# A change to a kernel

A Trainium2 kernel in Tile for eight cores. Each change is traced through the code before it is run; then its result is given, and at the end why.

## The inputs

From the reference program:

~~~python
D_MODEL = 1024
BATCH = 1
SEQ = 1024
DEPTH = 2
BLOCK = 128
N_META = 16
PAD = BLOCK - N_META
EPS = 1e-6
HEAD_DIM = 64
SWA_HEADS = 8
SWA_KV_HEADS = 2
SWA_GROUP = SWA_HEADS // SWA_KV_HEADS
WINDOW = 128
SB_HEADS = 4
SB_SUB = 64
GLA_HEADS = 4
GLA_DK = 32
GLA_DV = 64
GLA_GATE_RANK = 16
GLA_TAU = 16.0
GLA_CHUNK = 16
SWA_WIDTH = SWA_HEADS * HEAD_DIM
SB_WIDTH = SB_HEADS * HEAD_DIM
GLA_WIDTH = GLA_HEADS * GLA_DV
MIX_WIDTH = SWA_WIDTH + SB_WIDTH + GLA_WIDTH
SWA_KV_WIDTH = SWA_KV_HEADS * HEAD_DIM
GLA_K_WIDTH = GLA_HEADS * GLA_DK
IN_COLS = (SWA_WIDTH + 2 * SWA_KV_WIDTH) + 3 * SB_WIDTH + (2 * GLA_K_WIDTH + GLA_WIDTH + GLA_GATE_RANK + GLA_WIDTH)
PEER_HEADS = 8
N_KEYS = 64
N_EXPERTS = N_KEYS * N_KEYS
PEER_DK = 256
PEER_HALF = PEER_DK // 2
PEER_TOPK = 16
kernel_name = "hymba_swa_stickbreak_gla_peer"
_drawn_inputs = setup_float32
def setup_float32(seed: int = 0) -> dict:
    key = jax.random.key(0)
    ks = jax.random.split(key, 18)
    nrm = jax.random.normal
    f32 = jnp.float32
    return {
        "x": nrm(ks[0], (BATCH, SEQ, D_MODEL), f32),
        "meta_tokens": nrm(ks[1], (N_META, D_MODEL), f32),
        "attn_norm": 1.0 + 0.02 * nrm(ks[2], (DEPTH, D_MODEL), f32),
        "w_in": nrm(ks[3], (DEPTH, D_MODEL, IN_COLS), f32) * D_MODEL ** -0.5,
        "attn_sinks": 0.5 * nrm(ks[4], (DEPTH, SWA_HEADS), f32),
        "gla_gate_w2": nrm(ks[5], (DEPTH, GLA_GATE_RANK, GLA_K_WIDTH), f32) * GLA_GATE_RANK ** -0.5,
        "gla_gate_b": 0.1 * nrm(ks[6], (DEPTH, GLA_K_WIDTH), f32),
        "swa_out_norm": 1.0 + 0.02 * nrm(ks[7], (DEPTH, SWA_WIDTH), f32),
        "sb_out_norm": 1.0 + 0.02 * nrm(ks[8], (DEPTH, SB_WIDTH), f32),
        "gla_out_norm": 1.0 + 0.02 * nrm(ks[9], (DEPTH, GLA_WIDTH), f32),
        "w_out": nrm(ks[10], (DEPTH, MIX_WIDTH, D_MODEL), f32) * MIX_WIDTH ** -0.5,
        "ffn_norm": 1.0 + 0.02 * nrm(ks[11], (DEPTH, D_MODEL), f32),
        "peer_w_q": nrm(ks[12], (DEPTH, D_MODEL, PEER_HEADS * PEER_DK), f32) * D_MODEL ** -0.5,
        "peer_sub_keys": nrm(ks[13], (DEPTH, PEER_HEADS, 2, N_KEYS, PEER_HALF), f32) * PEER_HALF ** -0.5,
        "peer_u": nrm(ks[14], (DEPTH, N_EXPERTS, D_MODEL), f32) * D_MODEL ** -0.5,
        "peer_v": nrm(ks[15], (DEPTH, N_EXPERTS, D_MODEL), f32) * PEER_TOPK ** -0.5,
        "final_norm": 1.0 + 0.02 * nrm(ks[16], (D_MODEL,), f32),
    }
def setup_float32(seed=0):
    import zlib
    import numpy as np
    out = dict(_drawn_inputs(seed))
    spreads = {}
    factors = {'attn_sinks': 64.0,
     'gla_gate_b': 2.862,
     'swa_out_norm': 9.594,
     'sb_out_norm': 11.098,
     'gla_out_norm': 18.236,
     'ffn_norm': 10.199,
     'final_norm': 23.303}
    for name, (base, spread) in spreads.items():
        noise = np.random.default_rng([zlib.crc32(name.encode()), seed]).standard_normal(out[name].shape)
        drawn = base * np.exp(spread * noise) if base else spread * noise
        out[name] = __import__('jax').numpy.asarray(drawn.astype(out[name].dtype))
    for name, factor in factors.items():
        out[name] = (out[name] * factor).astype(out[name].dtype)
    return out
def setup_inputs():
    return {k: jnp.asarray(v).astype(jnp.bfloat16) for k, v in setup_float32(0).items()}
~~~

## The kernel

This version passes the check below. Parts that the changes do not touch are left out, as marked.

~~~python
import numpy as np
import ml_dtypes
import concourse.bass as bass
import concourse.tile as tile
from concourse import mybir
BF = mybir.dt.bfloat16
F16 = mybir.dt.float16
F32 = mybir.dt.float32
I32 = mybir.dt.int32
A = mybir.AluOpType
AF = mybir.ActivationFunctionType
AX = mybir.AxisListType
GROUP = [list(range(8))]
EPS = 1e-6
NEG = -30000.0
SLOT = 2048
RING = 12
NSTREAM = 4
def input_shard_spec():
    every = ("core_a", "core_b", "hbm")
    return {"x": (None, every, None), "peer_u": (None, every, None), "peer_v": (None, every, None), "peer_w_q": (None, None, every),
            "peer_sub_keys": (None, every, None, None, None)}
# ... lines 23 to 39 left out
def _consts():
# ... lines 41 to 46 left out
    iota128 = np.tile((p[None, :] % 32) * 128.0, (128, 1))
    iota = np.tile(p[None, :] * 1.0, (128, 1))
# ... lines 49 to 60 left out
    ci = np.tile((p % 64)[None, :64], (128, 1)).astype(np.int32)
    return cb.astype(ml_dtypes.bfloat16), cf, ci
def kernel(tc, ins, outs):
    nc = tc.nc
    V, S, G, PE = nc.vector, nc.scalar, nc.gpsimd, nc.tensor
    x, meta, out = ins["x"], ins["meta_tokens"], outs[0]
    NLSET = (AF.Ln, AF.Exp)
    phase = {"load": None, "since": [], "name": None}
    def order(a, b):
        tc.add_manual_dep(
            a.ins, b.ins.name, mybir.DependencyInfo(mybir.DependencyClass.NoSync, mybir.DependencyReason.SCHED_ONLY),
            reason="activation tables stay loaded through a phase",
        )
    def traced():
        return nc.cur_bb.bb.instructions
    def in_order(mark):
        last = {}
        for i_ in list(traced())[mark:]:
            if i_.engine not in (PE.engine, V.engine, S.engine) or "Remote" in type(i_).__name__:
                continue
            if i_.engine in last:
                tc.add_manual_dep(
                    i_, last[i_.engine],
                    mybir.DependencyInfo(mybir.DependencyClass.NoSync, mybir.DependencyReason.SCHED_ONLY),
                    reason="written order",
                )
            last[i_.engine] = i_.name
    def act_phase(name):
        p_ = S.preload_act_table_set(name)
        for q_ in phase["since"]:
            order(p_, q_)
        phase.update(load=p_, since=[], name=name)
    def act(out_, in_, func, **kw):
        i_ = S.activation(out_, in_, func, **kw)
        if func in NLSET or func in (AF.Softplus, AF.Gelu):
            order(i_, phase["load"])
            phase["since"].append(i_)
        return i_
    mm_last = [None]
    mm_wait = [None]
    def mm(o, l, r, start=True, stop=True, **k):
        i_ = PE.matmul(o, l, r, start=start, stop=stop, skip_group_check=True, **k)
        if mm_wait[0] is not None:
            order(i_, mm_wait[0])
            mm_wait[0] = None
        mm_last[0] = i_
        return i_
    mt_np, pc_np = _tables()
    cb_np, cf_np, ci_np = _consts()
    NCB = cb_np.shape[1] // 128
# ... lines 111 to 114 left out
    with (
        tc.sbuf_pool(name="c", bufs=1) as cp,
        tc.sbuf_pool(name="w", bufs=1) as wp,
        tc.sbuf_pool(name="ring", bufs=RING) as rp,
        tc.sbuf_pool(name="two", bufs=2) as tp,
        tc.psum_pool(name="pa", bufs=3) as pap,
        tc.psum_pool(name="pb", bufs=2) as pbp,
        tc.psum_pool(name="acc", bufs=1) as acp,
    ):
        SHARE = {
            "gel": "RS", "qT": "PT", "E": "P", "hg": "rg", "hgn": "rg", "yb": "sqh", "sqf": "qb2", "SW": "arg", "fo": "arg", "XN": "EV", "Yr": "EV", "xin": "P", "XZ": "PT", "EVK": "Gr", "FS": "arg", "sk": "sk", "Gs": "FQ", "vs": "spb", "FIN": "FQ",
            "C": "argq", "CF": "qE", "CI": "rc", "D": "rcx", "It": "sc", "If": "QX", "Vt": "M", "dup": "sqh", "DB": "qb",
            "Ymr": "arg", "yt": "sc", "xq": "mix", "jk": "qa",
        }
        def T(shape, dt, name, pool=None):
            return (pool or wp).tile(shape, dt, name=name, tag=SHARE.get(name, name))
        def ps(dt=F32, n=512):
            return pap.tile([128, n], dt, name="pa", tag="pa")
        def pb(dt=F32, n=512):
            return pbp.tile([128, n], dt, name="pb", tag="pb")
        def bank(tag, dt=F32, n=512):
            return acp.tile([128, n], dt, name=tag, tag=tag)
        def ring():
            return rp.tile([128, SLOT], BF, name="rs", tag="rs")
        def bc(ap, shape):
            return ap.to_broadcast(shape)
        pid = nc.sync.partition_id()
        vpid = nc.vector.partition_id()
        act_phase("natural_log_exp_and_others")
        cb = T([128, NCB, 128], BF, "cb", cp)
        xin = T([128, 1024], BF, "xin")
        xm = wp.tile([16, 1024], BF, name="xm", tag="PT")
# ... lines 147 to 153 left out
        gl = T([40, 128], BF, "gl", cp)
        gf = T([128, 3, 2, 8], F32, "gf", cp)
        cf = T([128, 8], F32, "cf", cp)
        nc.gpsimd.dma_start(out=ga[:], in_=ins["attn_norm"][:, :].rearrange("l (c p) -> (l c) p", p=128))
        nc.gpsimd.dma_start(out=cf[:], in_=cf_d[:, :])
        def spread_gains():
            pt = pb(BF, 1024)
            PE.transpose(pt[:, 0:16], ga[:], ident[0:16, 0:16])
            order(V.tensor_copy(gf[:, 0].rearrange("p l c -> p (l c)"), pt[:, 0:16]), hc)
        def spread_late_gains():
            pt = pb(BF, 1024)
            PE.transpose(pt[:, 0:40], gl[:], ident[0:40, 0:40])
            V.tensor_copy(gl3[:], pt[:, 32:40])
            V.tensor_copy(gf[:, 1].rearrange("p l c -> p (l c)"), pt[:, 0:16])
            V.tensor_copy(gf[:, 2, :, 0:4], pt[:, 16:24].rearrange("p (l c) -> p l c", l=2))
            V.tensor_copy(gf[:, 2, :, 4:6], pt[:, 24:28].rearrange("p (l c) -> p l c", l=2))
            V.tensor_copy(gf[:, 2, :, 6:8], pt[:, 28:32].rearrange("p (l c) -> p l c", l=2))
        ci = T([128, 64], I32, "ci", cp)
# ... lines 172 to 174 left out
        oneb = cf[:, 7:8]
        w2 = T([16, 2, 128], BF, "w2", cp)
# ... lines 177 to 181 left out
        def late_consts():
# ... lines 183 to 198 left out
            nc.gpsimd.dma_start(out=gl[32:40, :], in_=ins["final_norm"][:].rearrange("(c p) -> c p", p=128))
        def stream_kv(l, xg=None):
            r = []
            w = ins["w_in"][l].rearrange("(c p) n -> p c n", p=128)
# ... lines 203 to 213 left out
            return r
        def stream_rest(l, xg):
            w = ins["w_in"][l].rearrange("(c p) n -> p c n", p=128)
            def part(n, k, c0, c1, dep=None):
                r = []
                for i in range(8 // k):
                    t = ring()
                    v = t[:, 0 : k * n].rearrange("p (c n) -> p c n", c=k)
                    d = nc.sync.dma_start(out=v, in_=w[:, k * i : k * i + k, c0:c1])
                    if dep is not None:
                        after(d, dep)
                    r += [v[:, c, :] for c in range(k)]
                return r
            wsb = part(256, 8, 768, 1024, xg)
            wg = T([128, 8, 16], BF, "wg")
            with nc.allow_non_contiguous_dma(reason="gate columns"):
                d = nc.sync.dma_start(out=wg[:], in_=w[:, :, 2048:2064])
            if xg is not None:
                after(d, xg)
            return wsb, wg, part(512, 4, 0, 512, xg), lambda d: part(784, 2, 1536, 2320, d)
        def after(d, a):
            tc.add_manual_dep(
                d.ins, a.ins.name, mybir.DependencyInfo(mybir.DependencyClass.Sync, mybir.DependencyReason.DATA),
                reason="prefetch leaves the DMA engines to the exchange",
            )
        def stream_u(l, xw):
            r = []
            for i in range(2):
                t = ring()
                v = t[:].rearrange("p (j n) -> p j n", j=2)
                d = nc.sync.dma_start(out=v, in_=ins["peer_u"][l, 256 * i : 256 * i + 256, :].rearrange("(j p) n -> p j n", p=128))
                after(d, xw)
                r += [v[:, 0, :], v[:, 1, :]]
            return r
        def stream_wout(l, xs):
            r = []
            w = ins["w_out"][l]
            for i in range(4):
# ... lines 252 to 259 left out
                r += [v[:, 0, :], v[:, 1, :]]
            return r
        def load_fold(l, xw):
            t = ring()
            v = t[:].rearrange("p (c n) -> p c n", c=8)
            after(nc.sync.dma_start(out=v, in_=ins["peer_w_q"][l].rearrange("(c p) n -> p c n", p=128)), xw)
            sk = T([128, 128], BF, "sk")
            after(nc.sync.dma_start(out=sk[:], in_=ins["peer_sub_keys"][l, 0].rearrange("a n d -> (a n) d")), xw)
            return v, sk
        def fold(v, sk, held):
            WT = tp.tile([128, 2, 1024], BF, name="WT", tag="IO")
            KK = T([128, 128], BF, "KK")
            pt = ps(BF, 1024)
            PE.transpose(pt[:, 0:128], sk[:], ident)
            V.tensor_copy(KK[:], pt[:, 0:128])
            for a in range(2):
                if a:
                    yield
                pt = ps(BF, 1024)
                for c in range(8):
                    PE.transpose(pt[:, 128 * c : 128 * c + 128], v[:, c, 128 * a : 128 * a + 128], ident)
                V.tensor_copy(WT[:, a, :], pt[:])
            for q in range(2):
                yield
                if q == 0:
                    FS = held["FS"] = T([128, 1024], F16, "FS")
                pt = ps()
                for c in range(4):
                    for a in range(2):
                        o_ = 128 * c + 64 * a
                        mm(pt[:, o_ : o_ + 64], WT[:, a, 512 * q + 128 * c : 512 * q + 128 * c + 128], KK[:, 64 * a : 64 * a + 64])
                V.tensor_copy(FS[:, 512 * q : 512 * q + 512], pt[:])
        h = T([128, 8, 144], F32, "h", cp)
        wkv = stream_kv(0)
        late_consts()
        for q in range(2):
            pt = ps(BF, 1024)
            pv = pt[:, 0:576].rearrange("p (c t) -> p c t", c=4)
            for c in range(4):
# ... lines 299 to 302 left out
        def norm(l, which, TN, dst, TM=None, dst2=None):
            TM = TM or TN
            hgn = T([128, 8, 144], F32, "hgn")
            sq = T([128, 8, 144], BF, "sq")
            pt = ps()
            for q in range(2):
                hq = h[:, 4 * q : 4 * q + 4, 0:TN]
                if q:
                    V.tensor_tensor(out=sq[:, 4 * q : 4 * q + 4, 0:TN], in0=hq, in1=hq, op=A.mult)
                else:
                    act(sq[:, 4 * q : 4 * q + 4, 0:TN], hq, AF.Square)
                for c in range(4 * q, 4 * q + 4):
                    mm(pt[:, 0:TN], ones, sq[:, c, 0:TN], start=c == 0, stop=c == 7)
            for q in range(2):
                cq = slice(4 * q, 4 * q + 4)
                V.tensor_tensor(
                    out=hgn[:, cq, 0:TN], in0=h[:, cq, 0:TN], in1=bc(gf[:, which, l, cq].unsqueeze(2), [128, 4, TN]), op=A.mult,
                )
            rs = T([128, 144], F32, "rs_n")
            act(rs[:, 0:TN], pt[:, 0:TN], AF.Ln, bias=epsb, scale=1.0 / 1024)
            act(rs[:, 0:TN], rs[:, 0:TN], AF.Exp, scale=-0.5)
            for q in range(4):
                cq = slice(2 * q, 2 * q + 2)
                V.tensor_tensor(
                    out=dst[:, cq, 0:TM], in0=hgn[:, cq, 0:TM], in1=bc(rs[:, 0:TM].unsqueeze(1), [128, 2, TM]), op=A.mult,
                )
            if TM < TN:
                V.tensor_tensor(
                    out=dst2[:, :, TM:TN], in0=hgn[:, :, TM:TN], in1=bc(rs[:, TM:TN].unsqueeze(1), [128, 8, TN - TM]), op=A.mult,
                )
        xn0 = T([128, 8, 128], F16, "xn0", cp)
        G.memset(xn0[:], 0.0)
        EVS = T([128, 9, 65], F32, "EVS", cp)
        onesf = T([128, 144], F32, "onesf", cp)
        G.memset(onesf[:], 1.0)
        G.memset(onesf[:, 128:129], 0.0)
        turn = [0]
        def exchange(dst, src, **word):
            turn[0] = (turn[0] + 1) % NSTREAM
            with tc.collective(replica_groups=GROUP, shared_outs=[dst], sems=1, stream="s%d" % turn[0]) as cc:
                (recv,) = cc.sems
                inc = cc.remote_dma_broadcast_einops(dst, src, remote_sem=recv, **word)
                return cc.wait_inc(recv, inc, acquire=[dst])
        def gather(dst, src):
            return exchange(dst, src, repeat="R p f -> S p R f")
        for l in range(2):
            first = l == 0
            TQ = 144 if first else 128
            mark = len(traced())
            xn = T([128, 8, 144], F16, "xn")
            norm(l, 0, 144, xn)
            wsb, wg, wsa, later = stream_rest(l, None if first else xg)
            V.tensor_copy(xn0[:, :, 112:128], xn[:, :, 128:144])
            M = T([128, 768], BF, "M")
            EVK = T([128, 9, 256], BF, "EVK")
            EVR = T([128, 9, 512], BF, "EV")
            G.memset(EVR[:, 0, :], 0.0)
            km = T([128, 3, 16], BF, "km")
            vm = T([16, 640], BF, "vm")
            pk = ps()
            for c in range(8):
                for j, o_ in enumerate((256, 384, 0)):
                    mm(pk[:, 144 * j : 144 * j + 144], wkv[c][:, o_ : o_ + 128], xn[:, c, :], c == 0 and j == 0, c == 7)
            pkv = pk[:, 0:432].rearrange("p (j t) -> p j t", j=3)
            kvc = V.tensor_copy(M[:, 0:256].rearrange("p (j t) -> p j t", j=2), pkv[:, 0:2, 0:128])
            xk = gather(EVK[:, 1:9, :], M[:, 0:256])
            V.tensor_copy(M[:, 256:384], pkv[:, 2, 0:128])
            def vproj(dst, lhs, n):
                for c in range(8):
                    mm(dst[0:n, 0:128], lhs[:, c, 0:n], wkv[c][:, 128:256], c == 0, False)
                    mm(dst[0:n, 128:384], lhs[:, c, 0:n], wkv[c][:, 512:768], False, c == 7)
            pvv = ps()
            vproj(pvv, xn, 128)
            act(M[:, 384:768], pvv[:, 0:384], AF.Copy)
            xw = gather(EVR[:, 1:9, :], M[:, 256:768])
            V.tensor_copy(km[:], pkv[:, :, 128:144])
            V.tensor_copy(EVR[:, 0, 112:128], km[:, 2, :])
            wr = later(xw if first else xg)
            wqs, sk = load_fold(l, xw)
            us = stream_u(l, xw)
            qb = T([128, 2, 2, 144], BF, "qb")
            pqb = ps()
            for j in range(2):
                for c in range(8):
                    mm(pqb[:, TQ * j : TQ * j + TQ], wsb[c][:, 128 * j : 128 * j + 128], xn[:, c, 0:TQ], c == 0, c == 7)
            for g in range(2):
                V.tensor_scalar(
                    out=qb[:, :, g, 0:TQ], in0=pqb[:, 0 : 2 * TQ].rearrange("p (j t) -> p j t", j=2),
                    scalar1=cf[:, 4 + g : 5 + g], scalar2=0.125, op0=A.mult, op1=A.mult,
                )
            pq = ps()
            for c in range(8):
                mm(pq[0:16, 0:144], wg[:, c, :], xn[:, c, :], c == 0, c == 7)
            glr = T([16, 144], BF, "glr")
            V.tensor_copy(glr[:], pq[0:16, 0:144])
            pg = ps()
            mm(pg[:, 0:144], w2[:, l, :], glr[:])
            if first:
                order(V.tensor_scalar(out=ngb[:], in0=gb[:], scalar1=-1.0, scalar2=None, op0=A.mult), kvc)
            act_phase("softplus")
            sp_g = T([128, 144], F32, "sp_g")
            act(sp_g[:], pg[:, 0:144], AF.Softplus, bias=ngb[:, l : l + 1], scale=-1.0)
            cs = T([128, 144], F32, "cs")
            V.tensor_tensor_scan(cs[:], onesf[:], sp_g[:], 0.0, A.mult, A.add)
            spb = T([128, 9, 512], BF, "spb")
            RS = T([128, 8, 512], BF, "RS")
            def zmat(pz, b, last):
                n = 16 if b == 0 else 128
                if b == 8:
                    kb = M[:, 0:256].rearrange("p (c t) -> p c t", c=2)
                    mm(pz[:, 0:512], ident, bc(strict.unsqueeze(1), [128, 4, 128]), True, False)
                elif b == 0:
                    kb = km[:, 0:2, :]
                else:
                    kb = EVK[:, b, :].rearrange("p (c t) -> p c t", c=2)
                for c in range(2):
                    mm(pz[0:n, 256 * c : 256 * c + 256], kb[:, c, :], qb[:, c, :, 0:128], b != 8 and c == 0, last)
            def soft(b):
                n = 16 if b == 0 else 128
                pz = ps()
                zmat(pz, b, True)
                kw = {} if b in (0, 8) else {"bias": pc[:, 90 + b : 91 + b]}
                act(spb[0:n, b, :], pz[0:n, 0:512], AF.Softplus, **kw)
                if 1 <= b < 8:
                    V.tensor_tensor(out=RS[:, b - 1, :], in0=(RS[:, b, :] if b < 7 else spb[:, 8, :]), in1=spb[:, b, :], op=A.add)
            soft(8)
            pv0 = pb()
            for c in range(8):
                mm(pv0[:, 0:128], xn0[:, c, :], wkv[c][:, 128:256], c == 0, c == 7)
            act(EVR[:, 0, 128:256], pv0[:, 0:128], AF.Copy)
            refs = T([128, 6], F32, "refs")
            V.tensor_copy(refs[:, 0:4], cs[:, 15:128:32])
            V.tensor_copy(refs[:, 4:6], cs[:, 127:144:16])
            soft(7)
            soft(6)
            qa = T([128, 2, 4, 144], BF, "qa")
            wa = tp.tile([128, 8, 4, 128], BF, name="wa", tag="IO")
            for c in range(8):
# ... lines 441 to 443 left out
            def queries(q):
                pqa = pb()
                for j in range(2):
                    for c in range(8):
                        mm(pqa[:, TQ * j : TQ * j + TQ], wa[:, c, 2 * q + j, :], xn[:, c, 0:TQ], c == 0, c == 7)
                for g in range(2):
                    V.tensor_scalar(
                        out=qa[:, g, 2 * q : 2 * q + 2, 0:TQ], in0=pqa[:, 0 : 2 * TQ].rearrange("p (j t) -> p j t", j=2),
                        scalar1=cf[:, 4 + g : 5 + g], scalar2=None, op0=A.mult,
                    )
            soft(5)
            PV = T([128, 2, 128], BF, "PV")
            V.tensor_copy(PV[:, 0, :], EVR[:, bass.ds(vpid, 1), 0:128].rearrange("p a b -> p (a b)"))
            V.tensor_copy(PV[:, 1, :], EVR[:, bass.ds(vpid, 1), 128:256].rearrange("p a b -> p (a b)"))
            queries(0)
            soft(4)
# ... lines 460 to 465 left out
            def zmeta(pz, last):
                mm(pz[0:16, 0:64], ident[0:16, 0:16], bc(strict[0:16, 0:16].unsqueeze(1), [16, 4, 16]), True, False)
                for c in range(2):
                    mm(pz[0:16, 32 * c : 32 * c + 32], km[:, c, :], qb[:, c, :, 128:144], False, last)
            if first:
                pz = ps()
                zmeta(pz, True)
                act(spm[:].rearrange("p a b -> p (a b)"), pz[0:16, 0:64], AF.Softplus)
# ... lines 474 to 481 left out
            P = T([128, 8, 256], BF, "P")
            PT = T([128, 2, 8, 128], BF, "PT")
            def smax(np_, sl):
                V.scalar_tensor_tensor(
                    out=mx[0:np_, sl], in0=mx[0:np_, sl], scalar=0.125, in1=sinkb[0:np_, l, sl], op0=A.mult, op1=A.max,
                )
                V.tensor_scalar(out=nm[0:np_, sl], in0=mx[0:np_, sl], scalar1=-1.0, scalar2=None, op0=A.mult)
                V.tensor_tensor(out=es[0:np_, sl], in0=sinkb[0:np_, l, sl], in1=nm[0:np_, sl], op=A.add)
            def sden(np_, sl):
                V.tensor_tensor(out=den[0:np_, sl], in0=den[0:np_, sl], in1=es[0:np_, sl], op=A.add)
                V.reciprocal(den[0:np_, sl], den[0:np_, sl])
# ... lines 493 to 508 left out
            def sb_scores(b):
                n = 16 if b == 0 else 128
                pz = ps()
                zmat(pz, b, False)
                mm(pz[0:n, 0:512], tri[0:n, 0:n], spb[0:n, b, :], False, b == 8)
                if b < 8:
                    V_ = RS[:, b, :] if b < 7 else spb[:, 8, :]
                    mm(pz[0:n, 0:512], mones[:, 0:n], V_, False, True)
                return pz
            def sb_weights(b, pz):
                n = 16 if b == 0 else 128
                ab = tp.tile([128, 512], BF, name="ab", tag="ab")
                kw = {} if b in (0, 8) else {"bias": pc[:, 90 + b : 91 + b]}
                act(ab[0:n, :], pz[0:n, 0:512], AF.Exp, **kw)
                abt[b] = ab
            def sb_out(b):
                n = 16 if b == 0 else 128
                for c in range(2):
                    if b == 0:
                        vb = vm[:, 128 + 128 * c : 256 + 128 * c]
                    elif b == 8:
                        vb = M[:, 512 + 128 * c : 640 + 128 * c]
                    else:
                        vb = EVR[:, b, 256 + 128 * c : 384 + 128 * c]
                    mm(oB[:, 256 * c : 256 * c + 256], vb, abt[b][0:n, 256 * c : 256 * c + 256], b == 8 and c == 0, b == 0)
            def swa_weights(i):
                for hh in range(2 * i, 2 * i + 2):
                    act(
                        P[:, hh, :], zs[i][:, (hh % 2) * 256 : (hh % 2) * 256 + 256],
                        AF.Exp, bias=nm[:, hh : hh + 1], scale=0.125, accum_out=den[:, hh : hh + 1],
                    )
            def swa_scale(i):
                sden(128, slice(2 * i, 2 * i + 2))
                for hh in range(2 * i, 2 * i + 2):
                    V.tensor_scalar(out=P[:, hh, :], in0=P[:, hh, :], scalar1=den[:, hh : hh + 1], scalar2=None, op0=A.mult)
            def swa_turn(i):
                for w in range(2):
                    pt = pb(BF, 1024)
                    for e in range(4):
                        PE.transpose(pt[:, 128 * e : 128 * e + 128], P[:, 4 * i + e, 128 * w : 128 * w + 128], ident)
                    (V.tensor_copy if w else S.copy)(PT[:, w, 4 * i : 4 * i + 4, :].rearrange("p a b -> p (a b)"), pt[:, 0:512])
# ... lines 550 to 553 left out
            G.tensor_tensor(
                out=arg[:], in0=bc(cs[:, 0:128].unsqueeze(1), [128, 5, 128]), in1=bc(refs[:, 0:5].unsqueeze(2), [128, 5, 128]),
                op=A.subtract,
            )
            G.tensor_scalar(out=arg[:], in0=arg[:], scalar1=640.0, scalar2=None, op0=A.min)
            argq = T([128, 4, 128], F32, "argq")
            aq = argq[:, 0, :].rearrange("p (a b) -> p a b", a=4)
            G.tensor_tensor(
                out=aq, in0=bc(refs[:, 0:4].unsqueeze(2), [128, 4, 32]), in1=cs[:, 0:128].rearrange("p (a b) -> p a b", a=4),
                op=A.subtract,
            )
            G.tensor_scalar(out=argq[:, 0, :], in0=argq[:, 0, :], scalar1=640.0, scalar2=None, op0=A.min)
            G.tensor_scalar(out=argq[:, 1, :], in0=cs[:, 0:128], scalar1=-1.0, scalar2=None, op0=A.mult)
            G.tensor_scalar(out=argq[:, 2, 0:16], in0=cs[:, 128:144], scalar1=refs[:, 5:6], scalar2=640.0, op0=A.subtract, op1=A.min)
            G.tensor_scalar(out=argq[:, 2, 16:32], in0=cs[:, 128:144], scalar1=cs[:, 135:136], scalar2=640.0, op0=A.subtract, op1=A.min)
            G.tensor_scalar(out=argq[:, 2, 32:48], in0=argq[:, 2, 16:32], scalar1=-1.0, scalar2=640.0, op0=A.mult, op1=A.min)
            for i in range(4):
                swa_scores(i)
                if i % 2:
                    smax(128, slice(2 * i - 2, 2 * i + 2))
                    act(es[:, 2 * i - 2 : 2 * i + 2], es[:, 2 * i - 2 : 2 * i + 2], AF.Exp)
                    if i == 3:
                        swa_scale(0)
# ... lines 577 to 580 left out
            sb_out(8)
            mix = T([128, 8, 144], BF, "mix")
            sqh = T([128, 8, 128], BF, "sqh")
            rg = T([128, 8, 144], F32, "rg")[:, :, 0:128]
            halves = [slice(0, 64), slice(64, 128)]
            def parts(o_, k):
                if k == 0:
                    return [(slice(0, 128), slice(0, 4), o_[:].rearrange("p (c t) -> p c t", c=4))]
                ov = o_[:].rearrange("p (c g t) -> p g c t", c=2, g=2)
                return [(halves[g], slice(k, k + 2), ov[halves[g], g]) for g in range(2)]
            def head_norm(o_, k):
                n = 4 if k == 0 else 2
                pr = parts(o_, k)
                for r, cc_, ov in pr:
                    act(sqh[r, cc_, :], ov, AF.Square)
                yield
                pt = pb()
                pv = pt[:, 0 : 128 * n].rearrange("p (c t) -> p c t", c=n)
                mm(pv, ones64, sqh[:, k : k + n, :])
                rv = rg[:, k : k + n, :]
                act(rv, pv, AF.Ln, bias=epsb, scale=1.0 / 64)
                act(rv, rv, AF.Exp, scale=-0.5)
                yield
                if k == 6:
                    G.tensor_tensor(out=rv, in0=rv, in1=sg[:, :, 0:128], op=A.mult)
                for r, cc_, ov in pr:
                    for c in range(cc_.start, cc_.stop):
                        V.scalar_tensor_tensor(
                            out=mix[r, c, 0:128], in0=ov[:, c - cc_.start, :], scalar=gf[r, 2, l, c : c + 1], in1=rg[r, c, :],
                            op0=A.mult, op1=A.mult,
                        )
            if first:
                pm = T([128, 192], F32, "pm")
            def meta_steps():
                mxm, nmm, denm, esm = (T([16, 8], F32, n_) for n_ in ("mxm", "nmm", "denm", "esm"))
                pz = ps()
                mm(pz[0:16, 0:128], ident[0:16, 0:16], bc(own[0:16, 0:16].unsqueeze(1), [16, 8, 16]), True, False)
                for hh in range(8):
                    mm(pz[0:16, 16 * hh : 16 * hh + 16], qa[:, hh // 4, hh % 4, 128:144], km[:, 2, :], False, True)
                pzv = pz[0:16, 0:128].rearrange("p (h k) -> p h k", h=8)
                Pm = T([16, 8, 16], F32, "Pm")
# ... lines 622 to 625 left out
                V.tensor_scalar(out=nmm[:], in0=mxm[:], scalar1=-1.0, scalar2=None, op0=A.mult)
                V.tensor_tensor(out=esm[:], in0=sinkb[0:16, l, :], in1=nmm[:], op=A.add)
                act(esm[:], esm[:], AF.Exp)
                V.scalar_tensor_tensor(
                    out=Pm[:], in0=pzv, scalar=0.125, in1=bc(nmm[:].unsqueeze(2), [16, 8, 16]), op0=A.mult, op1=A.add,
                )
                act(Pm[:], Pm[:], AF.Exp)
                V.tensor_reduce(out=denm[:], in_=Pm[:], axis=AX.X, op=A.add)
                V.tensor_tensor(out=denm[:], in0=denm[:], in1=esm[:], op=A.add)
                V.reciprocal(denm[:], denm[:])
                V.tensor_tensor(out=Pb[:], in0=Pm[:], in1=bc(denm[:].unsqueeze(2), [16, 8, 16]), op=A.mult)
                yield
                pt = ps(BF, 1024)
                for hh in range(8):
                    PE.transpose(pt[0:16, 16 * hh : 16 * hh + 16], Pb[:, hh, :], ident[0:16, 0:16])
                V.tensor_copy(PTm[:], pt[0:16, 0:128])
                yield
                pz = ps()
                for g in range(2):
                    r = slice(64 * g, 64 * g + 64)
# ... lines 646 to 649 left out
                QM = T([128, 4, 16], BF, "QM")
# ... lines 651 to 678 left out
            FQ = T([128, 8, 1024], F16, "FQ")
# ... lines 680 to 697 left out
            KC = T([128, 5, 128], BF, "KC")
# ... lines 699 to 705 left out
            KM = T([128, 2, 16], BF, "KM")
# ... lines 707 to 712 left out
            vc = T([128, 256], BF, "vc")
            act(vc[:], pvc[:, 0:256], AF.Copy)
            act(vm[:, 384:640], pvc[0:16, 256:512], AF.Copy)
            swa_scale(2)
            pt = ps(BF, 1024)
            PE.transpose(pt[:, 0:128], KC[:, 4, :], ident)
            PE.transpose(pt[0:16, 128:256], KM[:, 0, :], ident)
            KT = T([128, 2, 128], BF, "KT")
# ... lines 721 to 724 left out
            sb_weights(5, pz)
            go(steps)
            swa_scale(3)
            if first:
                spread_late_gains()
            swa_turn(0)
            go(steps)
            hm = bc(cf[:, 0:4].unsqueeze(2), [128, 4, 128])
            qE = T([128, 2, 128], F32, "qE")
            V.tensor_tensor(out=qE[:], in0=argq[:, 0:2, :], in1=bc(qc[:, 0:128].unsqueeze(1), [128, 2, 128]), op=A.mult)
            QX = T([128, 4, 128], BF, "QX")
            G.tensor_tensor(out=QX[:], in0=bc(qE[:, 0, :].unsqueeze(1), [128, 4, 128]), in1=hm, op=A.mult)
            QI = T([128, 128], BF, "QI")
            V.tensor_copy(QI[:], qE[:, 1, :])
            pst = ps()
            mm(pst[:, 0:256], KT[:, 0, :], vc[:])
            mm(pst[:, 256:512], KT[0:16, 1, :], vm[:, 384:640])
            ST = T([128, 65], F32, "ST")
# ... lines 743 to 745 left out
            V.tensor_copy(ST[:, 64:65], refs[:, 4:5])
            xs = gather(EVS[:, 1:9, :], ST[:])
            wo = stream_wout(l, xs)
            swa_turn(1)
            go(steps)
            for hh in range(4):
                r = slice(32 * hh, 32 * hh + 32)
                V.tensor_copy(EVS[r, 0, 0:64], pst[r, 256 + 64 * hh : 256 + 64 * hh + 64])
            V.tensor_copy(EVS[:, 0, 64:65], refs[:, 5:6])
            prc = pb()
            for j in range(2):
                for c in range(8):
                    mm(prc[:, TQ * j : TQ * j + TQ], wr[c][:, 528 + 128 * j : 656 + 128 * j], xn[:, c, 0:TQ], c == 0, c == 7)
            rc = T([128, 2, 144], F32, "rc")
            rcx = T([128, 2, 144], F32, "rcx")
            V.tensor_copy(rc[:, :, 0:TQ], prc[:, 0 : 2 * TQ].rearrange("p (j t) -> p j t", j=2))
            G.tensor_scalar(out=rcx[:, :, 0:TQ], in0=rc[:, :, 0:TQ], scalar1=-43.0, scalar2=None, op0=A.max)
            for b in range(4, -1, -1):
                pz = sb_scores(b)
                sb_out(b + 1)
                sb_weights(b, pz)
                if b == 4:
                    oA = bank("oA")
                    for g in range(2):
                        r = slice(64 * g, 64 * g + 64)
                        mm(oA[r, :], M[:, 384 + 64 * g : 448 + 64 * g], PT[:, 0, 4 * g : 4 * g + 4, :], True, False)
                        mm(oA[r, :], PV[:, 1, 64 * g : 64 * g + 64], PT[:, 1, 4 * g : 4 * g + 4, :], False, True)
                    nA = head_norm(oA, 0)
                    go(nA)
                    psc = pb()
                    for j in range(4):
                        mm(psc[:, 128 * j : 128 * j + 128], KC[:, j, :], QX[:, :, 32 * j : 32 * j + 32])
                    sc = T([128, 4, 128], BF, "sc")
                    V.tensor_tensor(
                        out=sc[:].rearrange("p h (j t) -> p h j t", j=4),
                        in0=psc[:].rearrange("p (j h t) -> p h j t", j=4, h=4),
                        in1=bc(caus.rearrange("p (j t) -> p j t", j=4).unsqueeze(1), [128, 4, 4, 32]), op=A.mult,
                    )
                    go(steps)
                elif b == 3:
                    go(nA)
                    M9 = T([128, 9, 9], F32, "M9")
                    wb = T([128, 9], F32, "wb")
                    V.tensor_tensor(
                        out=M9[:], in0=bc(EVS[:, :, 64:65].rearrange("p b o -> p o b"), [128, 9, 9]),
                        in1=pc[:, 0:81].rearrange("p (a b) -> p a b", a=9), op=A.mult,
                    )
                    V.tensor_reduce(out=wb[:], in_=M9[:], axis=AX.X, op=A.add)
                    V.tensor_tensor(out=wb[:], in0=wb[:], in1=pc[:, 81:90], op=A.add)
                    act(wb[:], wb[:], AF.Exp, scale=-1.0 / 16)
                    SW = T([128, 9, 64], F32, "SW")
                    G.tensor_tensor(out=SW[:], in0=EVS[:, :, 0:64], in1=bc(wb[:].unsqueeze(2), [128, 9, 64]), op=A.mult)
                    go(folds)
                    sg = T([128, 2, 144], F32, "sg")
                    act(sg[:, :, 0:TQ], rcx[:, :, 0:TQ], AF.Exp, scale=-1.0)
                    act(sg[:, :, 0:TQ], sg[:, :, 0:TQ], AF.Ln, bias=oneb)
                    act(sg[:, :, 0:TQ], sg[:, :, 0:TQ], AF.Exp, scale=-1.0)
                    G.tensor_tensor(out=sg[:, :, 0:TQ], in0=sg[:, :, 0:TQ], in1=rc[:, :, 0:TQ], op=A.mult)
                    go(steps)
                elif b == 2:
                    go(nA)
                    go(folds)
                    SP = T([128, 64], F32, "SP")
                    V.tensor_reduce(out=SP[:], in_=SW[:].rearrange("p b d -> p d b"), axis=AX.X, op=A.add)
                    SX = T([128, 4, 64], BF, "SX")
                    V.tensor_tensor(
                        out=SX[:], in0=bc(SP[:].unsqueeze(1), [128, 4, 64]), in1=bc(cf[:, 0:4].unsqueeze(2), [128, 4, 64]), op=A.mult,
                    )
                    go(steps)
                elif b == 1:
                    go(folds)
                    go(steps)
                else:
                    go(folds)
                    FS = held["FS"]
                    after(G.tensor_copy(FS[:, 0:1], FS[:, 0:1]), xs)
                    gather(FQ[:], FS[:])
                    FQv = FQ[:].rearrange("p h (c n) -> p h c n", c=8)
                    for _ in steps:
                        pass
                    if first:
                        mparts = [(slice(0, 128), slice(0, 4), pm[:, 0:64].rearrange("p (c t) -> p c t", c=4))]
                        for k, off in ((4, 64), (6, 128)):
                            ov = pm[:, off : off + 64].rearrange("p (c g t) -> p g c t", c=2, g=2)
                            mparts += [(halves[g], slice(k, k + 2), ov[halves[g], g]) for g in range(2)]
                        sqm = T([128, 8, 16], BF, "sqm")
                        rm = T([128, 8, 16], F32, "rm")
                        for r, cc_, ov in mparts:
                            act(sqm[r, cc_, :], ov, AF.Square)
                        pt = pb()
                        mm(pt[:, 0:128], ones64, sqm[:].rearrange("p a b -> p (a b)"))
                        act(rm[:], pt[:, 0:128].rearrange("p (a b) -> p a b", a=8), AF.Ln, bias=epsb, scale=1.0 / 64)
                        act(rm[:], rm[:], AF.Exp, scale=-0.5)
                        V.tensor_tensor(out=rm[:], in0=rm[:], in1=bc(gf[:, 2, l, :].unsqueeze(2), [128, 8, 16]), op=A.mult)
                        V.tensor_tensor(out=rm[:, 6:8, :], in0=rm[:, 6:8, :], in1=sg[:, :, 128:144], op=A.mult)
                        for r, cc_, ov in mparts:
                            V.tensor_tensor(out=mix[r, cc_, 128:144], in0=ov, in1=rm[r, cc_, :], op=A.mult)
            oC = bank("oC")
            for c in range(2):
                o_ = oC[:, 256 * c : 256 * c + 256]
                mm(o_, vc[:, 128 * c : 128 * c + 128], sc[:, 2 * c : 2 * c + 2, :], c == 0, False)
                mm(o_, SX[:, 2 * c : 2 * c + 2, :], bc(QI[:].unsqueeze(1), [128, 2, 128]), False, c == 1)
            nC = head_norm(oC, 6)
            go(nC)
            sb_out(0)
            nB = head_norm(oB, 4)
            go(nB)
            go(nC)
            npb = 3 if first else 4
            pws = [ps() for _ in range(-(-8 // npb))]
            def project(cs):
                for c in cs:
                    for j in range(8):
                        o_ = pws[j // npb][:, TQ * (j % npb) : TQ * (j % npb) + TQ]
                        mm(o_, wo[c][:, 128 * j : 128 * j + 128], mix[:, c, 0:TQ], c == 0 and j % npb == 0, c == 5)
            project((0, 1))
# ... lines 862 to 875 left out
            def turn_u(i):
                upt[i] = bank(("oA", "oB", "oC", "oA")[i], BF, 1024)
                for c in range(8):
                    PE.transpose(upt[i][:, 128 * c : 128 * c + 128], us[i][:, 128 * c : 128 * c + 128], ident)
            def keep_u(i):
                act(uT[:, i].rearrange("p a b -> p (a b)"), upt[i][:], AF.Copy)
# ... lines 882 to 887 left out
            XN = T([128, 8, 1024], F16, "XN")
# ... lines 889 to 905 left out
            def top16(dst, src, n):
                for i in range(n):
                    V.max(out=dst[:, i, 0:8], in_=src[:, i, :])
                for i in range(n):
                    V.match_replace(out=src[:, i, :], in_to_replace=dst[:, i, 0:8], in_values=src[:, i, :], imm_value=-1e30)
                for i in range(n):
                    V.max(out=dst[:, i, 8:16], in_=src[:, i, :])
            def route(banks, nh, sfx, side=G):
                ns = 2 * nh
                E = T([128, ns, 64], F32, "E" + sfx)
# ... lines 916 to 933 left out
                C = T([128, nh, 50], F32, "C" + sfx)
                CI = T([128, nh, 50], I32, "CI" + sfx)
# ... lines 936 to 955 left out
                D = T([128, 3, nh * 16], I32, "D" + sfx)
                DB = T([128, 3, nh * 16], BF, "DB" + sfx)
# ... lines 958 to 966 left out
                Z = T([128, nh], F32, "Z" + sfx)
# ... lines 968 to 987 left out
            gel = T([128, 8, 4, 128], BF, "gel")
            def up(hf, i, cs=range(8), pt=None):
                pt = ps() if pt is None else pt
                for c in cs:
                    mm(pt[:], uT[:, i, c, :], XNv[:, 4 * hf : 4 * hf + 4, c, :], c == 0, c == 7)
                return pt
            def gelu(hf, i, pt):
                act(gel[:, 4 * hf : 4 * hf + 4, i, :], pt[:].rearrange("p (r t) -> p r t", r=4), AF.Gelu)
            if first:
                XZ = T([128, 8, 240], F16, "XZ")
# ... lines 998 to 1014 left out
            DB = next(rt)
# ... lines 1016 to 1032 left out
            def marks(q):
                IO = tp.tile([128, 32, 128], BF, name="IO", tag="IO")
                JO = tp.tile([128, 32, 32], BF, name="JO", tag="JO")
                onehots(IO[:], JO[:], dup, 32 * q, 32, iota128[:, 0:32], 32, G)
                held[q] = IO, JO
            def gates(q):
                IO, JO = held[q]
                for b0 in range(0, 32, 16):
                    pt = pb()
                    for t in range(16):
                        mm(pt[:, 32 * t : 32 * t + 32], IO[:, b0 + t, :], JO[:, b0 + t, :])
                    act(
                        Gs[:, q].rearrange("p r (i t) -> p (r i) t", i=4)[:, :, b0 : b0 + 16],
                        pt[:].rearrange("p (t j) -> p j t", j=32), AF.Copy,
                    )
                exchange(Gr[:, q], Gs[:, q], rearrange="R p (S) f -> S p R f")
            def weigh(q):
                V.tensor_tensor(out=Gr5[:, q], in0=Gr5[:, q], in1=gel[:, :, :, 32 * q : 32 * q + 32], op=A.mult)
            Yr = T([128, 4, 8, 256], BF, "Yr")
            def outputs(q):
                Ys = tp.tile([128, 8, 256], BF, name="Ys", tag="IO")
# ... lines 1054 to 1065 left out
            if not first:
                fo = T([128, 1024], BF, "fo")
                FIN = T([128, 8, 1024], BF, "FIN")
# ... lines 1069 to 1112 left out
            def meta_gates():
# ... lines 1114 to 1130 left out
                IOm = tp.tile([128, 16, 128], BF, name="IOm", tag="IO")
                JOm = tp.tile([128, 16, 4], BF, name="JOm", tag="JO")
# ... lines 1133 to 1171 left out
            def run(*gs):
                for g_ in gs:
                    go(g_)
# ... lines 1175 to 1201 left out
~~~

## The check

Each version is built for the chip and then run in the instruction-level simulator with its race detector on. The run must end, and the outputs must be finite and agree with the reference within bounds. A version can fail by a data race, a semaphore race, a deadlock, NaN or inf, wrong values, a read of memory that it has not written, or a refusal by the build. The simulator fills memory that was never written with NaN and refuses most reads of bytes that still belong to an earlier tile. Tile gives a tile its slot at its first write; tiles of one tag take their slots in the order in which the code first writes them, while other ready work may be reordered; a deadlock over slots is found when the kernel is built. The race detector takes semaphore waits and drains, with what follows from them, as order. Queue order serves between TensorE's matmuls and transposes, except in the row-tile case below; on another engine it does not order a compute instruction's write after an earlier compute instruction's read, whatever the distance. It also counts as data races, when nothing orders them, two engines on one PSUM bank and 32-partition quadrant, reads included; two matmuls from different row tiles of one tiling mode into one bank and quadrant; and two Pool instructions in which different Q7 cores both read or both write the same 16 partitions, the cores being counted from each operand's start partition. A wait on an engine's compute instruction covers its earlier compute instructions. Most reads of SBUF or PSUM bytes last written under another tensor's name are refused, padding included.

## Change 1, to the kernel above

~~~diff
--- before.py
+++ after.py
@@ -124,7 +124,7 @@
         SHARE = {
             "gel": "RS", "qT": "PT", "E": "P", "hg": "rg", "hgn": "rg", "yb": "sqh", "sqf": "qb2", "SW": "arg", "fo": "arg", "XN": "EV", "Yr": "EV", "xin": "P", "XZ": "PT", "EVK": "Gr", "FS": "arg", "sk": "sk", "Gs": "FQ", "vs": "spb", "FIN": "FQ",
             "C": "argq", "CF": "qE", "CI": "rc", "D": "rcx", "It": "sc", "If": "QX", "Vt": "M", "dup": "sqh", "DB": "qb",
-            "Ymr": "arg", "yt": "sc", "xq": "mix", "jk": "qa",
+            "Ymr": "arg", "yt": "sc", "og": "P", "xq": "mix", "jk": "qa",
         }
         def T(shape, dt, name, pool=None):
             return (pool or wp).tile(shape, dt, name=name, tag=SHARE.get(name, name))
@@ -283,7 +283,7 @@
                 yield
                 if q == 0:
                     FS = held["FS"] = T([128, 1024], F16, "FS")
-                pt = ps()
+                pt = bank("oA")
                 for c in range(4):
                     for a in range(2):
                         o_ = 128 * c + 64 * a
@@ -351,6 +351,7 @@
             mark = len(traced())
             xn = T([128, 8, 144], F16, "xn")
             norm(l, 0, 144, xn)
+            act_phase("softplus")
             wsb, wg, wsa, later = stream_rest(l, None if first else xg)
             V.tensor_copy(xn0[:, :, 112:128], xn[:, :, 128:144])
             M = T([128, 768], BF, "M")
@@ -361,8 +362,10 @@
             vm = T([16, 640], BF, "vm")
             pk = ps()
             for c in range(8):
-                for j, o_ in enumerate((256, 384, 0)):
+                for j, o_ in enumerate((256, 384)):
                     mm(pk[:, 144 * j : 144 * j + 144], wkv[c][:, o_ : o_ + 128], xn[:, c, :], c == 0 and j == 0, c == 7)
+            for c in range(8):
+                mm(pk[:, 288:432], wkv[c][:, 0:128], xn[:, c, :], False, c == 7)
             pkv = pk[:, 0:432].rearrange("p (j t) -> p j t", j=3)
             kvc = V.tensor_copy(M[:, 0:256].rearrange("p (j t) -> p j t", j=2), pkv[:, 0:2, 0:128])
             xk = gather(EVK[:, 1:9, :], M[:, 0:256])
@@ -371,39 +374,37 @@
                 for c in range(8):
                     mm(dst[0:n, 0:128], lhs[:, c, 0:n], wkv[c][:, 128:256], c == 0, False)
                     mm(dst[0:n, 128:384], lhs[:, c, 0:n], wkv[c][:, 512:768], False, c == 7)
-            pvv = ps()
-            vproj(pvv, xn, 128)
-            act(M[:, 384:768], pvv[:, 0:384], AF.Copy)
-            xw = gather(EVR[:, 1:9, :], M[:, 256:768])
+            def send_v():
+                pvv = ps()
+                vproj(pvv, xn, 128)
+                (S.copy if first else V.tensor_copy)(M[:, 384:768], pvv[:, 0:384])
+                xw = gather(EVR[:, 1:9, :], M[:, 256:768])
+                return xw
+            if first:
+                xw = send_v()
             V.tensor_copy(km[:], pkv[:, :, 128:144])
             V.tensor_copy(EVR[:, 0, 112:128], km[:, 2, :])
-            wr = later(xw if first else xg)
-            wqs, sk = load_fold(l, xw)
-            us = stream_u(l, xw)
+            pq = ps()
+            for c in range(8):
+                mm(pq[0:16, 0:144], wg[:, c, :], xn[:, c, :], c == 0, c == 7)
+            glr = T([16, 144], BF, "glr")
+            V.tensor_copy(glr[:], pq[0:16, 0:144])
             qb = T([128, 2, 2, 144], BF, "qb")
             pqb = ps()
             for j in range(2):
                 for c in range(8):
                     mm(pqb[:, TQ * j : TQ * j + TQ], wsb[c][:, 128 * j : 128 * j + 128], xn[:, c, 0:TQ], c == 0, c == 7)
+            pg = ps()
+            mm(pg[:, 0:144], w2[:, l, :], glr[:])
             for g in range(2):
                 V.tensor_scalar(
                     out=qb[:, :, g, 0:TQ], in0=pqb[:, 0 : 2 * TQ].rearrange("p (j t) -> p j t", j=2),
                     scalar1=cf[:, 4 + g : 5 + g], scalar2=0.125, op0=A.mult, op1=A.mult,
                 )
-            pq = ps()
-            for c in range(8):
-                mm(pq[0:16, 0:144], wg[:, c, :], xn[:, c, :], c == 0, c == 7)
-            glr = T([16, 144], BF, "glr")
-            V.tensor_copy(glr[:], pq[0:16, 0:144])
-            pg = ps()
-            mm(pg[:, 0:144], w2[:, l, :], glr[:])
             if first:
                 order(V.tensor_scalar(out=ngb[:], in0=gb[:], scalar1=-1.0, scalar2=None, op0=A.mult), kvc)
-            act_phase("softplus")
             sp_g = T([128, 144], F32, "sp_g")
             act(sp_g[:], pg[:, 0:144], AF.Softplus, bias=ngb[:, l : l + 1], scale=-1.0)
-            cs = T([128, 144], F32, "cs")
-            V.tensor_tensor_scan(cs[:], onesf[:], sp_g[:], 0.0, A.mult, A.add)
             spb = T([128, 9, 512], BF, "spb")
             RS = T([128, 8, 512], BF, "RS")
             def zmat(pz, b, last):
@@ -426,6 +427,13 @@
                 if 1 <= b < 8:
                     V.tensor_tensor(out=RS[:, b - 1, :], in0=(RS[:, b, :] if b < 7 else spb[:, 8, :]), in1=spb[:, b, :], op=A.add)
             soft(8)
+            if not first:
+                xw = send_v()
+            wr = later(xw if first else xg)
+            wqs, sk = load_fold(l, xw)
+            us = stream_u(l, xw)
+            cs = T([128, 144], F32, "cs")
+            V.tensor_tensor_scan(cs[:], onesf[:], sp_g[:], 0.0, A.mult, A.add)
             pv0 = pb()
             for c in range(8):
                 mm(pv0[:, 0:128], xn0[:, c, :], wkv[c][:, 128:256], c == 0, c == 7)
@@ -593,22 +601,20 @@
                 pr = parts(o_, k)
                 for r, cc_, ov in pr:
                     act(sqh[r, cc_, :], ov, AF.Square)
+                    V.tensor_tensor(
+                        out=og[r, cc_, :], in0=ov, in1=bc(gf[r, 2, l, cc_].unsqueeze(2), [r.stop - r.start, n, 128]), op=A.mult,
+                    )
                 yield
                 pt = pb()
                 pv = pt[:, 0 : 128 * n].rearrange("p (c t) -> p c t", c=n)
                 mm(pv, ones64, sqh[:, k : k + n, :])
                 rv = rg[:, k : k + n, :]
+                if k == 6:
+                    V.tensor_tensor(out=og[:, 6:8, :], in0=og[:, 6:8, :], in1=sg[:, :, 0:128], op=A.mult)
                 act(rv, pv, AF.Ln, bias=epsb, scale=1.0 / 64)
                 act(rv, rv, AF.Exp, scale=-0.5)
                 yield
-                if k == 6:
-                    G.tensor_tensor(out=rv, in0=rv, in1=sg[:, :, 0:128], op=A.mult)
-                for r, cc_, ov in pr:
-                    for c in range(cc_.start, cc_.stop):
-                        V.scalar_tensor_tensor(
-                            out=mix[r, c, 0:128], in0=ov[:, c - cc_.start, :], scalar=gf[r, 2, l, c : c + 1], in1=rg[r, c, :],
-                            op0=A.mult, op1=A.mult,
-                        )
+                V.tensor_tensor(out=mix[:, k : k + n, 0:128], in0=og[:, k : k + n, :], in1=rv, op=A.mult)
             if first:
                 pm = T([128, 192], F32, "pm")
             def meta_steps():
@@ -752,7 +758,7 @@
                 r = slice(32 * hh, 32 * hh + 32)
                 V.tensor_copy(EVS[r, 0, 0:64], pst[r, 256 + 64 * hh : 256 + 64 * hh + 64])
             V.tensor_copy(EVS[:, 0, 64:65], refs[:, 5:6])
-            prc = pb()
+            prc = ps()
             for j in range(2):
                 for c in range(8):
                     mm(prc[:, TQ * j : TQ * j + TQ], wr[c][:, 528 + 128 * j : 656 + 128 * j], xn[:, c, 0:TQ], c == 0, c == 7)
@@ -766,6 +772,7 @@
                 sb_weights(b, pz)
                 if b == 4:
                     oA = bank("oA")
+                    og = T([128, 8, 128], F32, "og")
                     for g in range(2):
                         r = slice(64 * g, 64 * g + 64)
                         mm(oA[r, :], M[:, 384 + 64 * g : 448 + 64 * g], PT[:, 0, 4 * g : 4 * g + 4, :], True, False)
@@ -796,24 +803,24 @@
                     SW = T([128, 9, 64], F32, "SW")
                     G.tensor_tensor(out=SW[:], in0=EVS[:, :, 0:64], in1=bc(wb[:].unsqueeze(2), [128, 9, 64]), op=A.mult)
                     go(folds)
-                    sg = T([128, 2, 144], F32, "sg")
-                    act(sg[:, :, 0:TQ], rcx[:, :, 0:TQ], AF.Exp, scale=-1.0)
-                    act(sg[:, :, 0:TQ], sg[:, :, 0:TQ], AF.Ln, bias=oneb)
-                    act(sg[:, :, 0:TQ], sg[:, :, 0:TQ], AF.Exp, scale=-1.0)
-                    G.tensor_tensor(out=sg[:, :, 0:TQ], in0=sg[:, :, 0:TQ], in1=rc[:, :, 0:TQ], op=A.mult)
                     go(steps)
                 elif b == 2:
                     go(nA)
                     go(folds)
+                    go(steps)
+                elif b == 1:
                     SP = T([128, 64], F32, "SP")
                     V.tensor_reduce(out=SP[:], in_=SW[:].rearrange("p b d -> p d b"), axis=AX.X, op=A.add)
                     SX = T([128, 4, 64], BF, "SX")
                     V.tensor_tensor(
                         out=SX[:], in0=bc(SP[:].unsqueeze(1), [128, 4, 64]), in1=bc(cf[:, 0:4].unsqueeze(2), [128, 4, 64]), op=A.mult,
                     )
-                    go(steps)
-                elif b == 1:
                     go(folds)
+                    sg = T([128, 2, 144], F32, "sg")
+                    act(sg[:, :, 0:TQ], rcx[:, :, 0:TQ], AF.Exp, scale=-1.0)
+                    act(sg[:, :, 0:TQ], sg[:, :, 0:TQ], AF.Ln, bias=oneb)
+                    act(sg[:, :, 0:TQ], sg[:, :, 0:TQ], AF.Exp, scale=-1.0)
+                    G.tensor_tensor(out=sg[:, :, 0:TQ], in0=sg[:, :, 0:TQ], in1=rc[:, :, 0:TQ], op=A.mult)
                     go(steps)
                 else:
                     go(folds)
~~~

### Trace

1. Hunks in order.
- `SHARE` gains `"og": "P"`, joining P, E and xin on one slot.
- `fold`: the q-loop takes `bank("oA")` instead of `ps()`.
- `act_phase("softplus")` moves to just after `norm(l, 0, 144, xn)`.
- The `pk` loop splits: columns 0:288 first, 288:432 in a second loop.
- `send_v()` wraps the v projection. It runs at the old place when `first`, after `soft(8)` otherwise. The gate projection (`pq`, `glr`, `pg`) is reordered around `pqb`, and `wr`, `wqs`, `us` and `cs` move after `soft(8)`.
- `head_norm`: new F32 `og`; gain and gate are applied to `og`, with one final multiply into `mix`.
- `prc` moves from `pb()` to `ps()`.
- `og` is made at b == 4; SP/SX move from b == 2 to b == 1, `sg` from b == 3 to b == 1.

2. Slot P. P is 8·256·2 = 4096 bytes per partition; `og` is 8·128·4 = 4096, so the tag does not grow. P is last read by `PE.transpose(... P[:, 4 * i + e, ...])` in `swa_turn(1)`, before the b-loop. The first write of `og` is in `go(nA)` at b == 4, so it waits only on earlier work. E is next on the tag, in `route`, which follows the projection that needs every part of `mix`. The order is P, og, E, with each reader before the next writer.

3. Bank oA. Which trip of `folds` reaches the q-loop? The fold's steps are KK with a=0, a=1, q=0, q=1. The passing code read SW at b == 2 after `go(folds)`, and FS shares tag `arg` with SW. FS first written at or before that call would wait on a later SW read, so q=0 came no earlier than b == 1. At b == 0 the whole of FS is gathered after one `go`, so q=0 falls at b == 1 and q=1 at b == 0.
The attention `oA` is written at b == 4. In the new `head_norm` both of its readers, Square and the `og` multiply, stand in step one, run at b == 4. The third step no longer touches `ov`. So oA is free at b == 1; q=1 waits on the copy of q=0; `turn_u(0)` waits on the copy of q=1. No waiter precedes its releaser.
Each fold matmul is a complete one with `start=True` on 64 columns, so cleared bits in that bank hurt no open group.

4. Tag `arg` after the move. At b == 1 the order is `V.tensor_reduce(out=SP[:], in_=SW...)`, then `go(folds)`, which first writes FS with `V.tensor_copy`. Had the reduce been placed after `go(folds)` there would be a slot cycle; it stands before.

5. `pk` accumulation. The first matmul, c=0 j=0, has start true and clears the whole bank's bits, as the Trainium skill says of `first_mm`. Columns 0:288 then set their own bits. The second loop's c=0 has start False on 288:432, whose bits are still clear: it overwrites, and c=1..7 add. All outputs span 128 partitions, so every quadrant is covered. `kvc` reads columns within 0:288 of each partition's bank only after both loops in the trace, and Tile serialises a same-bank pair of engines within one tensor.

6. Rotation of `pa`, 3 slots. Layer 0: pk, pvv, pq, pqb, pg, pz(8). pqb is fourth and needs pk freed: its last reader is the `km` copy, written before. pg needs pvv, freed by `S.copy`. pz(8) needs pq, freed by the `glr` copy. Layer 1: pk, pq, pqb, pg, pz(8), pvv. pg needs pk (km copy, earlier), pz(8) needs pq, pvv needs pqb, freed by the two `qb` operations, which are earlier on VectorE. With PE, V and S in written order every release precedes its waiter.
`prc` in `pa`: pst's readers, the EVS copies among them, precede it, and `rc` reads it at once, before `sb_scores(4)`.

7. Does any reader of the moved values come too early? `soft(8)` reads `M[:, 0:256]` and `qb`, both written. In layer 1 `M[:, 384:768]` is written by VectorE inside `send_v`, before the gather reads `M[:, 256:768]`. `cs` is first printed as read at `refs`, after its scan. `wr` is read later, at `prc` among other places. Ring slots are still first written in the order wr, fold, u, and xw is assigned before `load_fold(l, xw)` in both layers. The exchange order xk, xw, xs is unchanged, so `turn` gives the same streams and semaphores. `EVR[:, 0, 112:128]` is now written before the layer 1 gather into `EVR[:, 1:9, :]`; the two regions are disjoint.
`pvv` is now local to `send_v`; the left-out lines cannot be checked for it.

8. Activation tables. Between the new softplus load and the old place ScalarE does only copies, which the Trainium skill lists as filler in every set. The load is ordered after norm's Ln and Exp through `phase["since"]`, and Softplus after the load. `sg` at b == 1 uses Exp and Ln in the same phase as its neighbours, such as `sb_weights` Exp. The switch back lies in left-out lines that the diff does not touch.

9. `head_norm` arithmetic and shapes. k=0: ov [128,4,128]; `gf[r, 2, l, 0:4].unsqueeze(2)` is [128,4,1], broadcast to [128,4,128]. k=6: ov [64,2,128], gains [64,2,1] at the same partitions, output `og[r, 6:8, :]`; both halves fill all 128 rows. One PSUM input, SBUF output: legal. gf's third block is written by `spread_late_gains()` before `swa_turn(0)`, so before b == 4 in layer 0. The final product og·rv equals ov·gain·rstd, with sg multiplied in for k=6 only; `rv` is [128,n,128]. Two yields remain, so the `go` counts match.

10. Do ScalarE's Square and VectorE's multiply collide on one bank and quadrant, both reading oA? Nothing in the data flow orders two reads, and the check counts this. The two accesses are of one tile, and Tile's bank tracker serialises any same-bank pair of two engines within a tensor, reads included by that wording. The sequence S, V, S, V for the halves orders in trace direction, with no cycle.

11. `sg` uses. `V.tensor_tensor(... in1=sg[:, :, 0:128])` runs in step two of nC, after the b-loop; the meta use `sg[:, :, 128:144]` is at b == 0. Both follow the `G.tensor_tensor` at b == 1. Whether left-out `meta_steps` lines read `sg` is unseen; the printed gate for the meta rows is the `rm` multiply. The removed GpSimd write to `rv` leaves no reader expecting a gated `rg`. GpSimd's moved multiply starts at partition 0, like its printed neighbours, so cores keep their own partitions.

12. Weighing. No printed line yields a fault. The riskiest new access is the paired read of oA, oB and oC by ScalarE and VectorE, closed by the same-tensor bank serialisation. Next is FS after SW on `arg`, closed by the reduce standing before `go(folds)`. The forecast is that the version passes.

Verdict before the run: it passes the check (chance of passing: 87 in 100).

### Result

The version passed the check.

## Why change 1 passed

A near version deadlocked:

~~~text
concourse.bass_interp.DeadlockException: Deadlock detected!
Tile FS_897 (needed by I-907, InstTensorCopy from kernel.py::291) is waiting for a slot of tag 'arg' of pool 'w' (bufs=1); all of that tag's slots are held by SW_840.
Tile oA_930 (needed by I-931, InstMatmult from kernel.py::102) is waiting for a slot of tag 'oA' (without tag= or offset=, a tile's tag is its name) of pool 'acc' (bufs=1); all of that tag's slots are held by oA_898.
If the tiles on a line above must be live at the same time, raise bufs= for their tag or give some of them another tag.
[cut]
~~~

From that version to this one:

~~~diff
--- before.py
+++ after.py
@@ -810,5 +810,4 @@
                     go(steps)
                 elif b == 1:
-                    go(folds)
                     SP = T([128, 64], F32, "SP")
                     V.tensor_reduce(out=SP[:], in_=SW[:].rearrange("p b d -> p d b"), axis=AX.X, op=A.add)
@@ -817,4 +816,5 @@
                         out=SX[:], in0=bc(SP[:].unsqueeze(1), [128, 4, 64]), in1=bc(cf[:, 0:4].unsqueeze(2), [128, 4, 64]), op=A.mult,
                     )
+                    go(folds)
                     sg = T([128, 2, 144], F32, "sg")
                     act(sg[:, :, 0:TQ], rcx[:, :, 0:TQ], AF.Exp, scale=-1.0)
~~~

The change could most easily have broken in slot `arg`, which has one buffer. `SHARE` puts both `SW` and `FS` on it, so the first write of `FS` must wait until every reader of `SW` is done. The reader is `V.tensor_reduce(out=SP[:], in_=SW...`, which the change moves from b == 2 to b == 1. That is the trip in which `go(folds)` reaches the q == 0 part of `fold` and writes `FS` by `V.tensor_copy`. The passing version writes the reduce first and `go(folds)` after `SX`, so `SW` is released before `FS` asks for its slot.

The near version differs only in having `go(folds)` first. Its message says `FS_897`, needed by an `InstTensorCopy`, waits for `arg`, held by `SW_840`. The reduce that would free `SW` stands later on VectorE. What holds it behind the copy is likely the written order that `in_order` imposes; its call is not printed.

The second line follows from the first. `oA_898` is likely the q == 0 bank, whose reader is the blocked copy, and `oA_930` the q == 1 bank. In the passing version that copy runs, so `bank("oA")` in `fold` is released.

The rule comes from the code and the message: with one buffer, the old tile's last reader must be able to run before the new tile's first write.

On a chip. No chip run of this version is shown, and a pass in the simulator leaves that open.

The trace in hindsight. The forecast was right. Step 4 decided it: it names the slot cycle that would arise with the reduce after `go(folds)`, and the near version's run shows exactly that. Step 3's placing of q == 0 at b == 1 and q == 1 at b == 0 agrees with the four printed `go(folds)` calls, and the message fits it; that step inferred it partly from the earlier code having passed. Step 6 relied on PE, V and S being in written order, though the call of `in_order` is not printed. Steps 7, 8 and 11 leave unseen lines open. The pass settles for the simulator the paired reads of step 10 and the `pa` rotation of step 6.

To carry over. When a change moves the last reader of a tile into the stretch where another tile of the same one-buffer tag is first written, check that the reader is written before that first write, above all when both run on one engine kept in written order.
